# A change to a kernel

A Trainium2 kernel in raw Bass. Each change is traced through the code before it is run; then its result is given, and at the end why.

## The inputs

From the reference program:

~~~python
D_MODEL = 1024
BATCH = 1
SEQ = 256
DEPTH = 1
HEAD_DIM = 64
ROPE_THETA = 500000.0
LN_EPS = 1e-5
NSA_HEADS = 8
NSA_KV_HEADS = 2
CMP_LEN = 32
CMP_STRIDE = 16
CMP_HIDDEN = 128
SEL_BLOCK = 64
SEL_COUNT = 16
WINDOW = 512
NSA_Q_CHUNK = 64
FORCE_BONUS = 1e4
DSA_HEADS = 4
IDX_HEADS = 8
IDX_DIM = 32
DSA_TOPK_MAX = 256
DSA_Q_CHUNK = 128
MEM_HEADS = 4
MEM_LEN = 256
PEER_HEADS = 8
PEER_N_KEYS = 128
PEER_KEY_DIM = 256
PEER_TOPK = 16
PEER_CHUNK = 128
PEER_N_EXPERTS = PEER_N_KEYS * PEER_N_KEYS
DEEPNORM_ALPHA = (2.0 * DEPTH) ** 0.25
DEEPNORM_BETA = (8.0 * DEPTH) ** -0.25
IN_SPLITS = (
    NSA_HEADS * HEAD_DIM,
    6 * NSA_KV_HEADS * HEAD_DIM,
    3 * NSA_HEADS,
    DSA_HEADS * HEAD_DIM,
    2 * HEAD_DIM,
    IDX_HEADS * IDX_DIM,
    IDX_DIM,
    IDX_HEADS,
    MEM_HEADS * HEAD_DIM,
)
IN_WIDTH = sum(IN_SPLITS)
kernel_name = 'hybrid_nsa_dsa_mem_peer_deepnorm'
_drawn_inputs = setup_inputs
def setup_inputs(seed: int = 0) -> dict:
    key = jax.random.key(seed)
    ks = jax.random.split(key, 24)
    f32 = jnp.float32
    d = HEAD_DIM
    nrm = lambda k, shape, s: jax.random.normal(k, shape, f32) * s
    x = nrm(ks[0], (BATCH, SEQ, D_MODEL), 1.0)
    mem = nrm(ks[1], (BATCH, MEM_LEN, D_MODEL), 1.0)
    start = jax.random.randint(ks[2], (BATCH, 1), 0, 2048)
    positions = (start + jnp.arange(SEQ)[None, :]).astype(jnp.int32)
    half = PEER_KEY_DIM // 2
    return {
        'x': x,
        'mem': mem,
        'positions': positions,
        'w_in': nrm(ks[3], (DEPTH, D_MODEL, IN_WIDTH), D_MODEL ** -0.5),
        'nsa_pe_k': nrm(ks[4], (DEPTH, CMP_LEN, d), 0.1),
        'nsa_pe_v': nrm(ks[5], (DEPTH, CMP_LEN, d), 0.1),
        'nsa_cmp_w1_k': nrm(ks[6], (DEPTH, CMP_LEN * d, CMP_HIDDEN), (CMP_LEN * d) ** -0.5),
        'nsa_cmp_w2_k': nrm(ks[7], (DEPTH, CMP_HIDDEN, d), CMP_HIDDEN ** -0.5),
        'nsa_cmp_w1_v': nrm(ks[8], (DEPTH, CMP_LEN * d, CMP_HIDDEN), (CMP_LEN * d) ** -0.5),
        'nsa_cmp_w2_v': nrm(ks[9], (DEPTH, CMP_HIDDEN, d), CMP_HIDDEN ** -0.5),
        'w_mem_kv': nrm(ks[10], (DEPTH, D_MODEL, 2 * MEM_HEADS * d), D_MODEL ** -0.5),
        'w_out': nrm(ks[11], (DEPTH, D_MODEL, D_MODEL), D_MODEL ** -0.5 * DEEPNORM_BETA),
        'ln1_g': 1.0 + nrm(ks[12], (DEPTH, D_MODEL), 0.02),
        'ln1_b': nrm(ks[13], (DEPTH, D_MODEL), 0.02),
        'peer_w_query': nrm(ks[14], (DEPTH, D_MODEL, PEER_HEADS * PEER_KEY_DIM), D_MODEL ** -0.5),
        'peer_sub_keys_1': nrm(ks[15], (DEPTH, PEER_N_KEYS, half), half ** -0.5),
        'peer_sub_keys_2': nrm(ks[16], (DEPTH, PEER_N_KEYS, half), half ** -0.5),
        'peer_u': nrm(ks[17], (DEPTH, PEER_N_EXPERTS, D_MODEL), D_MODEL ** -0.5),
        'peer_v': nrm(ks[18], (DEPTH, PEER_N_EXPERTS, D_MODEL), DEEPNORM_BETA),
        'ln2_g': 1.0 + nrm(ks[19], (DEPTH, D_MODEL), 0.02),
        'ln2_b': nrm(ks[20], (DEPTH, D_MODEL), 0.02),
    }
def setup_inputs(seed=0):
    import zlib
    import numpy as np
    out = dict(_drawn_inputs(seed))
    spreads = {}
    factors = {'nsa_pe_k': 6.483, 'ln2_g': 2.842, 'ln2_b': 2.949}
    for name, (base, spread) in spreads.items():
        noise = np.random.default_rng([zlib.crc32(name.encode()), seed]).standard_normal(out[name].shape)
        drawn = base * np.exp(spread * noise) if base else spread * noise
        out[name] = jnp.asarray(drawn.astype(out[name].dtype))
    for name, factor in factors.items():
        out[name] = (out[name] * factor).astype(out[name].dtype)
    return out
~~~

## The kernel

This version passes the check below. Parts that the changes do not touch are left out, as marked.

~~~python
from contextlib import ExitStack
from itertools import chain
import numpy as np
import concourse.bass as bass
import concourse.mybir as mybir
F32 = mybir.dt.float32
F32R = mybir.dt.float32r
I32 = mybir.dt.int32
U32 = mybir.dt.uint32
ALU = mybir.AluOpType
ACT = mybir.ActivationFunctionType
AX_X = mybir.AxisListType.X
P = 128
D = 1024
S = 256
T = S // P
KD = D // P
# ... lines 18 to 20 left out
NC = (S - CMP_LEN) // CMP_STRIDE + 1
LP = CMP_LEN * HD // P
MEM = 256
TOPK_DSA = min(256, S // 4)
IDX_H, IDX_D = 8, 32
PH = 8
NK = 128
TK = 16
ALPHA = 2.0 ** 0.25
EPS = 1e-5
NEG = -1e38
# ... lines 32 to 42 stand in the diff
GB = 3
# ... lines 44 to 51 stand in the diff
C_IQ, C_IK = 1216, 1472
C_VC, C_VS, C_VW, C_VD, C_GATE, C_IW = 1504, 1632, 1760, 1888, 1952, 1976
C_ALL = 1984
# ... lines 55 to 93 left out
A_X = A_TT + SLOTS * S
A_PT = A_X + 1024
A_CX = A_PT + 1024
A_RT = A_CX + 1728
A_H = A_RT + 960
A_MQ = A_H + T * C_ALL
A_WMQ = A_MQ + 1536
MEM_PART = (1, 1, 0, 0, 2, 2)
A_ALL = 32768
assert A_WMQ + KD * 256 == A_ALL
A_WOUT = 0
A_RING = KD * D
RING = 7
A_XT1 = 16384
A_S1 = A_XT1 + 1024
A_EX = A_S1 + 2048
A_R = A_EX + 1024
A_EQ = A_R + 1472
# ... lines 112 to 117 stand in the diff
         + [(1, kind, g, hs) for kind in ("sel", "win") for hs in PAIRS for g in range(2)]
         + [(0, "mem", 0, EVEN), (0, "mem", 0, ODD)]
         + [(1, "dsa", 0, EVEN), (1, "dsa", 0, ODD), (1, "mem", 0, EVEN), (1, "mem", 0, ODD)])
NU = len(UNITS)
FIRST1 = 6
MEM0 = 14
DSA1 = 16
TURNS = ([("u", 0), ("u", 1), ("u", 2), ("u", 3), ("u", 4), ("u", 5), ("u", 6), ("u", 7),
# ... lines 126 to 132 stand in the diff
        def sb(name, shape, dt=F32):
            return ctx.enter_context(nc.sbuf_tensor(name, shape, dt))
        def sem(name):
            return ctx.enter_context(nc.semaphore(name))
# ... lines 137 to 140 left out
        lo = nc.alloc_sbuf_tensor_at("lo", [P, VR, 1024], F32R, offset=slab_at)
        hi = nc.alloc_sbuf_tensor_at("hi", [P, VH, 1024], F32R, offset=slab_at + 4 * 8320)
        hi_raw = slab[:, 8320:12416].rearrange("p (b n) -> p b n", b=VH)
        x1hl = nc.alloc_sbuf_tensor_at("x1hl", [P, KD, 2, S], F32R, offset=slab_at + 4 * 12416)
        xs_at = nc.sbuf_base
        xs = sb("xs", [P, T, D])
        ahl_at = nc.sbuf_base
        ahl_raw = sb("ahl_raw", [P, 1024])
        ahl = nc.alloc_sbuf_tensor_at("ahl", [P, 2, 2, S], F32R, offset=ahl_at)
        gel = sb("gel", [P, 2, S])
        hot2 = nc.alloc_sbuf_tensor_at("hot2", [P, 2, 4, P], F32R, offset=ahl_at)
        pair = nc.alloc_sbuf_tensor_at("pair", [P, 2, 4, 2, P], F32R, offset=slab_at + 4 * 4096)
# ... lines 153 to 157 left out
        ps = ctx.enter_context(nc.psum_tensor("ps", [P, 8, 512], F32))
        def ar(at, n):
            return arena[:, at:at + n]
# ... lines 161 to 164 left out
        def small(n):
            at[0] += n
            assert at[0] <= 8320 - 6144 - K_ALL
# ... lines 168 to 183 left out
        gcoef = small(16)
        pe_sb = small(2 * LP).rearrange("p (a l) -> p a l", a=2)
        assert at[0] <= 8320 - 6144 - K_ALL - 4 * S
# ... lines 187 to 193 stand in the diff
        w_t = ar(A_WIN, KD * C_ALL).rearrange("p (k n) -> p k n", k=KD)
        arena_at = slab_at - 4 * A_ALL
        w_lo = nc.alloc_sbuf_tensor_at("w_lo", [P, KD, C_ALL], F32R, offset=arena_at)
        w_hi = {1: nc.alloc_sbuf_tensor_at("w_hi1", [P, KD, 512], F32R, offset=slab_at),
                2: nc.alloc_sbuf_tensor_at("w_hi2", [P, KD, 512], F32R, offset=slab_at + 4 * 8320),
                3: nc.alloc_sbuf_tensor_at("w_hi3", [P, KD, CHUNKS[3][1]], F32R, offset=arena_at + 4 * A_MQ)}
        xT_hi = nc.alloc_sbuf_tensor_at("xT_hi", [P, KD, S], F32R, offset=slab_at + 4 * 4096)
# ... lines 201 to 206 stand in the diff
        rawf = slab[:, 0:4096]
        w_mk = rawf[:, 0:2048].rearrange("p (k n) -> p k n", k=KD)
        w_mv = rawf[:, 2048:4096].rearrange("p (k n) -> p k n", k=KD)
        oT = [rawf[:, 1024 * t:1024 * (t + 1)] for t in range(T)]
        sc = [(rawf[:, 2048:4096] if t == 0 else ar(A_S1, 2048)).rearrange("p (b n) -> p b n", b=2 * PH)
# ... lines 212 to 218 left out
        rt = ar(A_RT, 960)
        flat = ar(A_RT, 960).rearrange("p (a l g b) -> p a l g b", a=2, l=LP, g=2)
        TT = ar(A_TT, SLOTS * S).rearrange("p (s t) -> p s t", s=SLOTS)
        xb = [ar(A_X, 512), ar(A_X + 512, 512), ar(A_X2, 512)]
        PT = ar(A_PT, 1024).rearrange("p (b n) -> p b n", b=2)
        rl = [ar(A_PT, 1024).rearrange("p (i a s) -> p i a s", i=4, a=2),
              ar(A_RING + 5 * 1024, 2048).rearrange("p (i a s) -> p i a s", i=4, a=2)]
        ocs = [oh[:, 1 - t, :, :, :].rearrange("p a b c -> p (a b c)") for t in range(T)]
        ghk = ar(A_CX, 32)
        ghv = ar(A_CX + 32, 256).rearrange("p (g j b) -> p g j b", g=2, j=4)
        vbd = ar(A_CX + 288, 512).rearrange("p (g j n) -> p g j n", g=2, j=4)
        pc = ar(A_CX + 800, 120).rearrange("p (h b) -> p h b", h=8)
        pcp = ar(A_CX + 920, 256).rearrange("p (h b) -> p h b", h=8)
        pcT = ar(A_CX + 1176, 512).rearrange("p (t g s) -> p t g s", t=T, g=2)
# ... lines 233 to 235 left out
        x1T = [ar(A_XT0, 1024).rearrange("p (k t) -> p k t", k=KD), ar(A_XT1, 1024).rearrange("p (k t) -> p k t", k=KD)]
        V = ar(A_V, 512).rearrange("p (t b k) -> p t b k", t=T, b=2 * PH)
        IX = ar(A_V + 512, 512).bitcast(U32).rearrange("p (t b k) -> p t b k", t=T, b=2 * PH)
        IF = ar(A_R, 256).rearrange("p (b k) -> p b k", b=2 * PH)
        cand = ar(A_R + 256, PH * NCAND).rearrange("p (h c) -> p h c", h=PH)
        cande = ar(A_R + 656, PH * NCAND).rearrange("p (h c) -> p h c", h=PH)
        tv = ar(A_R + 1056, 128).rearrange("p (h k) -> p h k", h=PH)
        ti = ar(A_R + 1184, 128).bitcast(U32).rearrange("p (h k) -> p h k", h=PH)
        tf = ar(A_R + 1312, 128).rearrange("p (h k) -> p h k", h=PH)
        gs = ar(A_R + 1440, 16)
        ex = ar(A_EX, 768).rearrange("p (t a s) -> p t a s", t=T, a=3)
        te = ar(A_EX + 768, 256).rearrange("p (t h k) -> p t h k", t=T, h=PH)
        eq = [ar(A_EQ, PH * HK * NLEAD), ar(A_EQ + PH * HK * NLEAD, PH * HK * NCAND)]
        assert A_END <= A_WMQ
        G = arena[:, :].rearrange("p (c t) -> p c t", c=NK)
        ln2_sb = ar(0, 2048).rearrange("p (a n) -> p a n", a=2)
        a_tail = nc.alloc_sbuf_tensor_at("a_tail", [P, NT, 2, S], F32R, offset=slab_at - 4 * (A_ALL - 2048))
        bnst = ar(4096, T * 12).rearrange("p (t a n) -> p t a n", t=T, a=2)
        mean2 = ar(4096 + 12 * T, T * 2).rearrange("p (t n) -> p t n", t=T)
        l_const, l_pos, l_pe, l_x = sem("l_const"), sem("l_pos"), sem("l_pe"), sem("l_x")
        l_mT, l_wmk, l_wmv, l_wmq = (sem(n) for n in ("l_mT", "l_wmk", "l_wmv", "l_wmq"))
        l_w = [sem(f"l_wtok{n}") for n in range(len(CHUNKS))]
# ... lines 258 to 264 stand in the diff
        x_hi, x_lo, wt_hi, wt_lo = sem("x_hi"), sem("x_lo"), sem("wt_hi"), sem("wt_lo")
        pe_memp, mem_saved = sem("pe_memp"), sem("mem_saved")
# ... lines 267 to 277 left out
        pe_pT, pT_saved, pe_pv = sem("pe_pT"), sem("pT_saved"), sem("pe_pv")
        nsa_scaled, pair_scaled, pe_mix = sem("nsa_scaled"), sem("pair_scaled"), sem("pe_mix")
        var1, root1 = sem("var1"), sem("root1")
# ... lines 281 to 286 stand in the diff
        pool_first, pool_hot = sem("pool_first"), sem("pool_hot")
        act_dist = sem("act_dist")
# ... lines 289 to 305 left out
        def last_of(t, k):
            return max(u for u in range(NU) if UNITS[u][0] == t and UNITS[u][1] == k)
        def nth(*event):
            return TURNS.index(event)
        def gate_banks(g):
            return slice(2 + 2 * (g % GB), 4 + 2 * (g % GB))
        def gated_by(c):
            return 4 * sum(at_ <= c for at_ in GROUP_AT)
# ... lines 314 to 316 left out
        def u_rest_of(c):
            b = c % UR
# ... lines 319 to 324 stand in the diff
            return (3, 2, 0, 1)[c % VH]
        block = ctx.enter_context(nc.Block())
        @block.sync
        def _(sp):
            for k in range(0, KD, 2):
                sp.dma_start(xT_sb[:, k:k + 2, :], xT[:, k:k + 2, :]).then_inc(l_first[k // 2], 16)
                sp.dma_start(w_t[:, k:k + 2, 0:512], w_tok[:, k:k + 2, 0:512]).then_inc(l_first[k // 2], 16)
            for k in range(0, KD, 2):
                sp.dma_start(w_t[:, k:k + 2, 512:1024], w_tok[:, k:k + 2, 512:1024]).then_inc(l_second[k // 2], 16)
            for n, (c0, w) in list(enumerate(CHUNKS))[2:]:
                sp.dma_start(w_t[:, :, c0:c0 + w], w_tok[:, :, c0:c0 + w]).then_inc(l_w[n], 16)
            sp.dma_start(memT_sb, memT).then_inc(l_mT, 16)
            sp.wait_ge(pe_proj, T * len(CHUNKS) - 2)
            sp.dma_start(w_mk, w_memk).then_inc(l_wmk, 16)
            sp.dma_start(w_mv, w_memv).then_inc(l_wmv, 16)
            sp.wait_ge(pe_proj, T * len(CHUNKS) - 1)
            sp.dma_start(w1[:, 0], w1k).then_inc(l_w1, 16)
            sp.dma_start(w1[:, 1], w1v).then_inc(l_w1, 16)
            sp.wait_ge(pe_proj, T * len(CHUNKS))
# ... lines 344 to 353 stand in the diff
                sp.dma_start(u_raw(c), uT[c]).then_inc(u_in[c % UR], 16)
            for j in range(RING - 2):
                load_query(j)
            sp.wait_ge(pe_hid, 2)
            sp.dma_start(ln_sb, ln1.partition_broadcast(P)).then_inc(l_ln1, 16)
            sp.wait_ge(idx_read, 16)
            for j in range(RING - 2, RING):
# ... lines 361 to 379 stand in the diff
                if c == 0:
                    sp.wait_ge(pe_g, GN)
                elif c == 2:
                    sp.wait_ge(pre_gated, GN)
                elif 4 <= c < VR:
                    sp.wait_ge(pe_h, (NK - 2, NK - 1, NK, NK - 4)[c - 4])
                elif c >= VR:
                    sp.wait_ge(pe_y, c - VR + 1)
                sp.dma_start(raw[:, v_slot(c), :], pv[c]).then_inc(v_in[c % VR], 16)
            for t in range(T):
                for half in range(2):
                    cs = slice(half * 512, (half + 1) * 512)
                    sp.wait_ge(y_ready, 2 * t + half + 1)
                    sp.dma_start(out[t * P:(t + 1) * P, cs], xs[:, t, cs]).then_inc(stored, 16)
            sp.wait_ge(stored, 32 * T)
        @block.gpsimd
        def _(pool):
# ... lines 397 to 401 left out
            pool.dma_start(subk_sb, subk).then_inc(l_sk, 16)
            def onehots(g):
# ... lines 404 to 407 left out
                    if q == POOL_FIRST[-1]:
                        ins.then_inc(pool_first, 1)
# ... lines 410 to 415 stand in the diff
                                        ).then_inc(u_lo_pool, 1)
            pool.wait_ge(table_ready, 1)
            for g in range(GN):
# ... lines 419 to 422 left out
        def _(pe):
            def mm(o, lhsT, rhs, start, stop):
                return nc.tensor.matmul(o, lhsT, rhs, start=start, stop=stop, skip_group_check=True)
            def advance(work, n):
                for _ in range(n):
                    next(work, None)
            def project_first():
                for k in range(KD):
                    if k % 2 == 0:
                        pe.wait_ge(l_first[k // 2], 32)
                    for t in range(T):
                        last = mm(ps[:, 4 + t, :], xT_sb[:, k, t * P:(t + 1) * P], w_t[:, k, 0:512], k == 0, k == KD - 1)
                        if k == KD - 1:
                            last.then_inc(pe_proj, 1)
            def project(i0, i1):
                for i in range(i0, i1):
# ... lines 439 to 447 left out
                    for k in range(KD):
# ... lines 449 to 451 left out
                        ts = slice(t * P, (t + 1) * P)
                        products = ((xT_hi[:, k, ts], w_hi[n][:, k, :]), (xT_lo[:, k, ts], w_hi[n][:, k, :]),
                                    (xT_hi[:, k, ts], w_lo[:, k, c0:c0 + w]))
                        for m, ops in enumerate(products):
                            last = mm(ps[:, 4 + i % 2, 0:w], *ops, k == 0 and m == 0, k == KD - 1 and m == 2)
# ... lines 457 to 594 left out
            def turn(u):
# ... lines 596 to 598 left out
                pe.wait_ge(pT_saved, nth("u", u))
                for b in range(n):
                    last = nc.tensor.transpose(ps[:, 2, b * P:(b + 1) * P], xb[u % 3][:, b * P:(b + 1) * P], ident)
                last.then_inc(pe_pT, 1)
            def outputs(u):
                t, k, g, heads = UNITS[u]
                nb = width(t, k) // P
                pe.wait_ge(pT_saved, nth("u", u) + 1)
# ... lines 607 to 612 left out
                for i, j in enumerate(heads):
                    for b in range(nb):
                        if k == "sel":
                            v = h[:, b, C_VS + g * HD:C_VS + (g + 1) * HD]
                        elif k == "win":
                            v = h[:, b, C_VW + g * HD:C_VW + (g + 1) * HD]
                        elif k == "dsa":
# ... lines 620 to 624 left out
                        else:
                            c0 = (0 if k == "dsa" else S) + j * HD
# ... lines 627 to 629 left out
                        last = mm(o, PT[:, u % 2, n * P:(n + 1) * P], v, first, True)
                last.then_inc(pe_pv, 1)
            def turn_out(t, part):
                if part == 0:
# ... lines 634 to 636 left out
                pe.wait_ge(pT_saved, nth("o", t, part))
                for i in range(4):
                    last = nc.tensor.transpose(ps[:, 2, i * P:(i + 1) * P],
                                               ocs[t][:, (4 * part + i) * P:(4 * part + i + 1) * P], ident)
                last.then_inc(pe_pT, 1)
            def mix(t):
# ... lines 643 to 646 left out
                else:
                    pe.wait_ge(exp_done, NU)
                for part in parts:
                    pe.wait_ge(pT_saved, nth("o", t, part) + 1)
                    for half in range(2):
                        for k in range(4 * part, 4 * part + 4):
                            first, final = (part, k % 4) == (parts[0], 0), (part, k % 4) == (parts[1], 3)
                            last = mm(ps[:, 4 * (1 - t) + half, :], oT[t][:, k * P:(k + 1) * P],
# ... lines 655 to 658 left out
            def turn_x1(t):
# ... lines 660 to 662 left out
                pe.wait_ge(pT_saved, nth("x", t, 0))
                for part in range(2):
                    for i in range(4):
# ... lines 666 to 692 stand in the diff
            project_first()
            for _ in project(2, DONE[0]):
                pass
# ... lines 696 to 801 left out
            advance(mix1, 8)
            turn_out(1, 1)
# ... lines 804 to 814 stand in the diff
                else:
                    pe.wait_ge(u_lo, c + 1 - pool_lows(c))
                if c >= 2:
                    pe.wait_ge(gelu_done, c - 1)
                for k in range(KD):
                    ks = slice(k * P, (k + 1) * P)
                    ws = ((hi[:, c % UH, ks], 0), (hi[:, c % UH, ks], 1), (u_rest_of(c)[:, ks], 0))
                    for m, (w, part) in enumerate(ws):
                        last = mm(ps[:, c % 2, 0:S], w, x1hl[:, k, part, :], k == 0 and m == 0,
# ... lines 824 to 831 left out
            def gates(g):
# ... lines 833 to 838 left out
                for q in range(4):
                    last = mm(banks[:, q // 2, (q % 2) * S:(q % 2 + 1) * S], hot2[:, g % 2, q, :],
                              pair[:, g % 2, q, :, :].rearrange("p a n -> p (a n)"), q % 2 == 0, True)
                last.then_inc(pe_g, 1)
            pe.wait_ge(x1_split, 4)
            for c in range(NK):
                if c == NTURN:
                    turn_routes()
                for g in range(GN):
                    if GROUP_AT[g] == c:
                        gates(g)
                expert_in(c)
            def expert_out(c):
# ... lines 852 to 854 left out
                for t in range(T):
                    for m, (part, v) in enumerate(((0, vh), (0, vl), (1, vh))):
                        for half in range(2):
                            last = mm(ps[:, 4 + 2 * t + half, :], ahl[:, c % 2, part, t * P:(t + 1) * P],
                                      v[:, half * 512:(half + 1) * 512], c == 0 and m == 0, c == NK - 1 and m == 2)
                last.then_inc(pe_y, 1)
            pe.wait_ge(pre_gated, GN)
            for c in range(NK - NT):
                expert_out(c)
            for t, halves in ((0, (0, 1)), (1, (0,)), (1, (1,))):
                for c in range(NK - NT, NK):
# ... lines 866 to 868 left out
                    for m, (part, v) in enumerate(((0, vh), (0, vl), (1, vh))):
                        for half in halves:
                            last = mm(ps[:, 4 + 2 * t + half, :], at_[:, part, :], v[:, half * 512:(half + 1) * 512],
# ... lines 872 to 874 left out
        def _(act):
# ... lines 876 to 878 left out
            def save_projection(t, n):
# ... lines 880 to 882 left out
                nc.scalar.copy(h[:, t, c0:c0 + w], ps[:, 4 + i % 2, 0:w]).then_inc(h_saved, 1)
# ... lines 884 to 887 left out
            def save_memory(m):
                act.wait_ge(pe_memp, m + 1)
                nc.scalar.copy(mq[:, MEM_PART[m], m % 2, :], ps[:, 4 + m % 2, 0:S]).then_inc(mem_saved, 1)
            def save_tokens(t, q):
                act.wait_ge(pe_tr, t * 4 + q + 1)
                v = ps[:, q if t == 0 else 3, :].rearrange("p (s n) -> p s n", s=4)
                if q < 3:
                    nc.scalar.copy(TT[:, 4 * q:4 * q + 4, t * P:(t + 1) * P], v).then_inc(tr_saved, 1)
                else:
                    nc.scalar.copy(TT[0:64, 12:16, t * P:(t + 1) * P], v[0:64])
                    if t == 0:
                        nc.scalar.copy(TT[64:128, 12:16, 0:P - 1], v[64:128, :, 1:P]).then_inc(tr_saved, 1)
                    else:
                        nc.scalar.copy(TT[64:128, 12:16, P - 1:2 * P - 1], v[64:128]).then_inc(tr_saved, 1)
# ... lines 902 to 918 left out
            def save_cmp(t):
                act.wait_ge(pe_cT, t + 1)
                nc.scalar.copy(pcT[:, t, :, :], ps[:, 3, 256:512].rearrange("p (g s) -> p g s", g=2)
# ... lines 922 to 932 left out
            def save_turn(u):
                t, k, g, heads = UNITS[u]
                n = len(heads) * width(t, k)
                act.wait_ge(pe_pT, nth("u", u) + 1)
                if u >= 2:
                    act.wait_ge(pe_pv, u - 1)
                nc.scalar.copy(PT[:, u % 2, 0:n], ps[:, 2, 0:n]).then_inc(pT_saved, 1)
            def save_out_turn(t, part):
                act.wait_ge(pe_pT, nth("o", t, part) + 1)
                nc.scalar.copy(oT[t][:, part * 512:(part + 1) * 512], ps[:, 2, :]).then_inc(pT_saved, 1)
# ... lines 943 to 945 left out
            def save_x1_turn(t):
                for part in range(2):
# ... lines 948 to 963 stand in the diff
                    act.wait_ge(pe_h, c - UH + 1)
                nc.scalar.copy(hi[:, c % UH, :], u_raw(c)).then_inc(u_hi, 1)
            def split_tokens(t):
# ... lines 967 to 969 left out
                ts = slice(t * P, (t + 1) * P)
                nc.scalar.copy(xT_hi[:, :, ts], xT_sb[:, :, ts]).then_inc(x_hi, 1)
            def split_chunk(n):
# ... lines 973 to 975 left out
                for k in range(0, KD, 2):
                    if n == 1:
                        act.wait_ge(l_second[k // 2], 16)
                    nc.scalar.copy(w_hi[n][:, k:k + 2, :], w_t[:, k:k + 2, c0:c0 + w]).then_inc(wt_hi, 1)
# ... lines 980 to 1058 left out
            save_cmp(1)
            save_turn(19)
            save_out_turn(1, 0)
# ... lines 1062 to 1076 stand in the diff
                if n:
                    if c >= N0 + 2:
                        act.wait_ge(gated, c - N0 - 1)
                    ins = nc.scalar.activation(gel[:, c % 2, 0:n], ps[:, c % 2, 0:n], ACT.Gelu)
                if n < S:
                    ins = nc.scalar.activation(arena[:, c * S + n:(c + 1) * S], ps[:, c % 2, n:S], ACT.Gelu)
# ... lines 1083 to 1087 left out
            def save_routes():
                for t in range(T):
                    act.wait_ge(pe_rT, t + 1)
                    nc.scalar.copy(tbl[:, t * P:(t + 1) * P, 0:3].rearrange("p t a -> p a t"),
                                   ps[:, 2 + t, 0:3 * P].rearrange("p (a n) -> p a n", a=3)).then_inc(rT_saved, 1)
            def pairs(g):
# ... lines 1094 to 1098 left out
                before = sum(len(ACT_HOT[i % len(ACT_HOT)]) for i in range(g))
# ... lines 1100 to 1105 left out
                for n, (o, code) in enumerate(hots):
                    act.wait_ge(act_dist, before + n + 1)
                    nc.scalar.activation(o, o.bitcast(F32), ACT.Relu, scale=-1.0, bias=1.0)
                for n, q in enumerate(ACT_PAIR):
# ... lines 1110 to 1113 left out
            def save_low(g):
# ... lines 1115 to 1117 left out
                nc.scalar.copy(low[:, g % 2], ps[:, gate_banks(g), :].rearrange("p b (q a c) -> p a c (b q)", q=2, a=2)[:, 0]
                               ).then_inc(low_saved, 1)
            def v_split(c):
# ... lines 1121 to 1125 left out
                nc.scalar.copy(hi[:, v_hi_slot(c), :], raw[:, v_slot(c), :]).then_inc(v_hi, 1)
            for c in range(NK):
                gelu(c)
                if c + UH == NROUTE - 1:
                    route_exp()
                if c == NTURN - 1:
                    save_routes()
                if c == NTURN:
                    pairs(0)
                for g in range(GN):
                    if GROUP_AT[g] == c + 1:
                        save_low(g)
                for g in range(1, GN):
# ... lines 1139 to 1152 left out
        def _(dve):
# ... lines 1154 to 1193 left out
            def rest_tokens(t):
                dve.wait_ge(x_hi, t + 1)
                ts = slice(t * P, (t + 1) * P)
                v.tensor_tensor(xT_lo[:, :, ts], xT_sb[:, :, ts], xT_hi[:, :, ts].bitcast(F32), ALU.subtract).then_inc(x_lo, 1)
            def rest_chunk(n):
                c0, w = CHUNKS[n]
                for k in range(0, KD, 2):
                    dve.wait_ge(wt_hi, 4 * (n - 1) + k // 2 + 1)
                    v.tensor_tensor(w_lo[:, k:k + 2, c0:c0 + w], w_t[:, k:k + 2, c0:c0 + w],
                                    w_hi[n][:, k:k + 2, :].bitcast(F32), ALU.subtract).then_inc(wt_lo, 1)
# ... lines 1204 to 1315 left out
            def maxima(u):
# ... lines 1317 to 1319 left out
                if u >= 3:
                    dve.wait_ge(pe_pT, nth("u", u - 3) + 1)
# ... lines 1322 to 1324 left out
                else:
                    bias = dbias[:, t, 0:w] if k == "dsa" else kc[:, K_TRI + S - w:K_TRI + S]
# ... lines 1327 to 1332 left out
            def weights(t, k):
                dve.wait_ge(exp_done, last_of(t, k) + 1)
                c = {"sel": slice(0, 8), "win": slice(8, 16), "mem": slice(16, 24)}[k]
# ... lines 1336 to 1340 left out
            def scale_selected(t):
                dve.wait_ge(pe_pv, last_of(t, "sel") + 1)
# ... lines 1343 to 1347 left out
            def add_window(t):
                dve.wait_ge(pe_pv, last_of(t, "win") + 1)
                dve.wait_ge(nsa_scaled, 2 * t + 1)
                for hh in range(8):
                    cs = slice(hh * HD, (hh + 1) * HD)
# ... lines 1353 to 1360 left out
            def scale_pair(t):
                dve.wait_ge(pe_pv, last_of(t, "mem") + 1)
# ... lines 1363 to 1365 left out
            def norm_sum(t):
                for half in range(2):
                    cs = slice(half * 512, (half + 1) * 512)
# ... lines 1369 to 1375 left out
            def norm_centre(t):
                dve.wait_ge(var1, t + 1)
                for half in range(2):
                    cs = slice(half * 512, (half + 1) * 512)
                    did(v.scalar_tensor_tensor(out=xs[:, t, cs], in0=xs[:, t, cs], scalar=mean1[:, t, 0:1],
                                               in1=ln_sb[:, 0, cs], op0=ALU.subtract, op1=ALU.mult))
            def norm_scale(t):
# ... lines 1383 to 1385 left out
                for half in range(2):
                    cs = slice(half * 512, (half + 1) * 512)
# ... lines 1388 to 1399 stand in the diff
                    c = filled[0]
                    if c not in POOL_LOW:
                        dve.wait_ge(u_hi, c + 1)
                        v.tensor_tensor(u_rest_of(c), u_raw(c), hi[:, c % UH, :].bitcast(F32), ALU.subtract).then_inc(u_lo, 1)
                    filled[0] += 1
            steps = [0]
            def pace():
                steps[0] += 1
                while filled[0] < NROUTE and FILL_AT[filled[0]] == steps[0]:
                    fill()
            def top16(jobs):
                for o in (0, 8):
                    for vals, _, s in jobs:
# ... lines 1413 to 1418 left out
                    if o == 0:
                        settle()
                        for vals, _, s in jobs:
                            did(v.match_replace(s, vals[:, 0:8], s, TAKEN))
# ... lines 1423 to 1429 stand in the diff
            index_sum(0)
            maxima(0)
# ... lines 1432 to 1494 left out
            norm_scale(0)
            dve.wait_ge(l_x, 32)
# ... lines 1497 to 1504 stand in the diff
                settle()
                i1 = IF.rearrange("p (h a) k -> p h a k", a=2)[:, :, 0, :]
# ... lines 1507 to 1511 left out
                for r0, r, c0, c1, at0 in RUNS:
                    c = c1 - c0
                    sl = slice(at0, at0 + r * c)
                    for o, a1, a2 in ((cand, v1, v2), (cande, i1, i2)):
                        did(v.tensor_tensor(o[:, :, sl].rearrange("p h (r c) -> p h r c", r=r),
                                            a1[:, :, r0:r0 + r].unsqueeze(3).to_broadcast([P, PH, r, c]),
                                            a2[:, :, c0:c1].unsqueeze(2).to_broadcast([P, PH, r, c]), ALU.add))
                    pace()
                settle()
                top16([(tv[:, hh, :], ti[:, hh, :], cand[:, hh, :]) for hh in range(PH)])
                v.tensor_tensor(te[:, t], tv, tv[:, :, 0:1].to_broadcast([P, PH, TK]), ALU.subtract).then_inc(g_shift, 1)
                did(v.tensor_copy(tf, ti))
                settle()
                for part, h0, h1 in ((0, 0, PH), (1, 0, PH // 2), (1, PH // 2, PH)):
                    nh, n = h1 - h0, NCAND if part else NLEAD
                    eqh = eq[part][:, h0 * HK * n:h1 * HK * n].rearrange("p (h k c) -> p h k c", h=nh, k=HK)
                    tfp = tf[:, h0:h1, part * HK:(part + 1) * HK]
# ... lines 1529 to 1544 left out
                did(v.tensor_scalar(ex[:, t, 0, :], ex[:, t, 0, :], -MAGIC, None, ALU.add))
                settle()
                did(v.scalar_tensor_tensor(out=ex[:, t, 1, :], in0=ex[:, t, 0, :], scalar=-float(NK), in1=tfl,
# ... lines 1548 to 1560 stand in the diff
                dve.wait_ge(g_exp, t + 1)
                did(v.tensor_reduce(gs[:, 0:PH], te[:, t], AX_X, ALU.add))
                settle()
                did(v.reciprocal(gs[:, PH:2 * PH], gs[:, 0:PH]))
                settle()
                v.tensor_tensor(ex[:, t, 2, :].rearrange("p (h k) -> p h k", h=PH), te[:, t],
                                gs[:, PH:2 * PH].unsqueeze(2).to_broadcast([P, PH, TK]), ALU.mult
                                ).then_inc(route_ready, 1)
            def tables():
# ... lines 1570 to 1572 left out
                v.tensor_tensor(tbl[:, :, 2], tbl[:, :, 2], tbl[:, :, 3], ALU.subtract).then_inc(table_ready, 1)
                dve.wait_ge(table_ready, 1)
            def onehots(g):
                if g >= 2:
                    dve.wait_ge(pe_g, g - 1)
                for q in DVE_PAIR:
                    for part in range(2):
                        ins = v.tensor_scalar(pair[:, g % 2, q, part, :], iota, tbl[:, 4 * g + q, 0:1],
                                              tbl[:, 4 * g + q, 2 + part:3 + part], ALU.is_equal, ALU.mult)
                ins.then_inc(dve_hot, 1)
            def gate_group(g):
                k = GROUP_AT[g]
# ... lines 1585 to 1593 left out
            def block_gate(c):
# ... lines 1595 to 1597 left out
                a = arena[:, c * S:c * S + n]
                v.tensor_tensor(a, gel[:, c % 2, 0:n], a, ALU.mult).then_inc(gated, 1)
            assert filled[0] == NROUTE and steps[0] >= FILL_AT[-1]
            while filled[0] < N0 - 1:
# ... lines 1602 to 1606 left out
            assert filled[0] == N0 + 1
            def v_rest(c):
                dve.wait_ge(v_hi, c + 1)
                v.tensor_tensor(lo[:, v_slot(c), :], raw[:, v_slot(c), :], hi[:, v_hi_slot(c), :].bitcast(F32),
                                ALU.subtract).then_inc(v_lo, 1)
            def a_split(c):
                if c == 0:
                    dve.wait_ge(pre_gated, GN)
                if c >= N0:
                    dve.wait_ge(gated, c - N0 + 1)
                if 2 <= c < NK - NT:
                    dve.wait_ge(pe_y, c - 1)
                a = arena[:, c * S:(c + 1) * S]
# ... lines 1620 to 1622 left out
                v.tensor_tensor(o[:, 1, :], a, o[:, 0, :].bitcast(F32), ALU.subtract).then_inc(a_lo, 1)
# ... lines 1624 to 1663 left out
def kernel(**inputs):
# ... lines 1665 to 1677 left out
    wq = a["peer_w_query"][0]
# ... lines 1679 to 1703 left out
~~~

## The check

Each version is built for the chip and then run in the instruction-level simulator with its race detector on. The run must end, and the outputs must be finite and agree with the reference within bounds. A version can fail by a data race, a semaphore race, a deadlock, NaN or inf, wrong values, a read of memory that it has not written, or a refusal by the build. The simulator fills memory that was never written with NaN and refuses most reads of bytes that still belong to an earlier tile.

## Change 1, to the kernel above

~~~diff
--- before.py
+++ after.py
@@ -32,11 +32,11 @@
 TAKEN = -3e38
 TWO_PI = (6.28125, 0.0019350051879882812, 2 * np.pi - 6.28125 - 0.0019350051879882812)
 PI_IN = 3.1415925
-N0 = 33
-NROUTE = 29
-NTURN = 30
-FILL_AT = (54, 55, 57, 66, 68, 68, 76, 79, 79, 86, 89, 89, 97, 99, 99, 106, 109, 109, 119, 120, 120, 123, 124,
-           124, 127, 128, 129, 130, 131,)
+N0 = 36
+NROUTE = 32
+NTURN = 33
+FILL_AT = (59, 61, 72, 73, 74, 74, 77, 78, 78, 81, 82, 82, 85, 86, 86, 93, 96, 96, 103, 106, 106, 119, 120,
+           120, 123, 124, 124, 127, 128, 128, 130, 131,)
 GN = S // 4
 UR, UH = 5, 3
 VR, VH = 8, 4
@@ -44,8 +44,8 @@
 DVE_PAIR, ACT_PAIR = (0, 1), (2, 3)
 POOL_FIRST = (2, 3)
 ACT_HOT = ((0,), ())
-POOL_LOW = range(5, 26, 3)
-GROUP_AT = [N0 + g * (123 - N0) // 63 for g in range(GN)]
+POOL_LOW = range(5, 32, 3)
+GROUP_AT = [N0 + g * (125 - N0) // 63 for g in range(GN)]
 NT = 4
 MAGIC = 1.5 * 2 ** 23
 C_NQ, C_KC, C_KS, C_KW, C_DQ, C_KD = 0, 512, 640, 768, 896, 1152
@@ -112,6 +112,13 @@
 A_END = A_EQ + PH * HK * (NLEAD + NCAND)
 A_XT0 = A_WMQ
 A_V = A_ALL - 1024
+ALONE = 5
+A_WQH, WQH = A_EQ, 5
+A_MORE, MORE = A_WQH + WQH * D, 3
+assert A_MORE + MORE * D <= A_WMQ
+STEPS = ([(0, j) for j in range(ALONE)] + [(T, j) for j in range(ALONE, 2 * PH)]
+         + [(1, j) for j in range(ALONE)])
+SCORED = [(t, j) for who, j in STEPS for t in range(T) if who in (t, T)]
 ALL4, PAIRS, EVEN, ODD = (0, 1, 2, 3), ((0, 1), (2, 3)), (0, 2), (1, 3)
 UNITS = ([(0, kind, g, ALL4) for kind in ("sel", "win") for g in range(2)]
          + [(0, "dsa", 0, EVEN), (0, "dsa", 0, ODD)]
@@ -126,7 +133,7 @@
           ("u", 8), ("u", 9), ("u", 10), ("u", 11), ("u", 12), ("u", 13), ("u", 14), ("u", 15),
           ("o", 0, 0), ("o", 0, 1), ("u", 16), ("u", 17), ("u", 18), ("u", 19), ("o", 1, 0), ("o", 1, 1)]
          + [("x", 0, 0), ("x", 0, 1), ("x", 1, 0), ("x", 1, 1)])
-FIRST_HI = (22, 23, 26)
+FIRST_HI = (18, 19, 21)
 def peer_layer_kernel(nc, x, xT, memT, positions, w_tok, w_memq, w_memk, w_memv, w1k, w1v, w2k, w2v, peT,
                       w_out, ln1, wq, subk, uT, pv, ln2, consts, out):
     with ExitStack() as ctx:
@@ -187,7 +194,7 @@
         tbl = slab[:, 8320 - 4 * S:8320].rearrange("p (t a) -> p t a", a=4)
         w2k_sb = gel[:, 1, 0:P]
         w2v_sb = gel[:, 1, P:P + HD]
-        qT = gel[:, 0, :].rearrange("p (b t) -> p b t", b=2)
+        qT = gel
         subk_sb = slab[:, 8320 - 2 * P:8320].rearrange("p (a n) -> p a n", a=2)
         low = slab[:, 6144 + P:6144 + P + 8 * P].rearrange("p (b c q) -> p b c q", b=2, q=4)
         dup = ahl_raw[:, 0:768]
@@ -201,6 +208,10 @@
         xT_lo = nc.alloc_sbuf_tensor_at("xT_lo", [P, KD, S], F32R, offset=xs_at)
         w_mq = ar(A_WMQ, KD * 256).rearrange("p (k n) -> p k n", k=KD)
         w_o = ar(A_WOUT, KD * D).rearrange("p (k n) -> p k n", k=KD)
+        ring_lo = nc.alloc_sbuf_tensor_at("ring_lo", [P, RING, 1024], F32R, offset=arena_at + 4 * A_RING)
+        more = ar(A_MORE, MORE * 1024).rearrange("p (b n) -> p b n", b=MORE)
+        more_lo = nc.alloc_sbuf_tensor_at("more_lo", [P, MORE, 1024], F32R, offset=arena_at + 4 * A_MORE)
+        wq_hi = nc.alloc_sbuf_tensor_at("wq_hi", [P, WQH, 1024], F32R, offset=arena_at + 4 * A_WQH)
         ring = ar(A_RING, RING * 1024).rearrange("p (b n) -> p b n", b=RING)
         h = ar(A_H, T * C_ALL).rearrange("p (t n) -> p t n", t=T)
         mq = ar(A_MQ, 1536).rearrange("p (a b s) -> p a b s", a=3, b=2)
@@ -258,7 +269,7 @@
         l_first = [sem(f"l_first{k}") for k in range(KD // 2)]
         l_second = [sem(f"l_second{k}") for k in range(KD // 2)]
         l_w1, l_w2, l_wo, l_ln1 = sem("l_w1"), sem("l_w2"), sem("l_wo"), sem("l_ln1")
-        l_ring = [sem(f"l_ring{b}") for b in range(RING)]
+        l_ring = [sem(f"l_ring{b}") for b in range(RING + MORE)]
         l_sk, l_ln2 = sem("l_sk"), sem("l_ln2")
         warm_zero = sem("warm_zero")
         pe_proj, h_saved = sem("pe_proj"), sem("h_saved")
@@ -281,6 +292,7 @@
         x1_ready, x1_split = sem("x1_ready"), sem("x1_split")
         pe_q, q_saved, pe_sk, sk_saved = sem("pe_q"), sem("q_saved"), sem("pe_sk"), sem("sk_saved")
         topped = sem("topped")
+        q_hi, q_lo, x1_kept = sem("q_hi"), sem("q_lo"), sem("x1_kept")
         g_shift, g_exp, route_ready = sem("g_shift"), sem("g_exp"), sem("route_ready")
         pe_rT, rT_saved = sem("pe_rT"), sem("rT_saved")
         table_ready = sem("table_ready")
@@ -319,6 +331,14 @@
             return lo[:, b, :] if b < 4 else hi[:, 3, :]
         def pool_lows(c):
             return sum(b <= c for b in POOL_LOW)
+        def query_raw(n):
+            b = n % (RING + MORE)
+            return ring[:, b, :] if b < RING else more[:, b - RING, :]
+        def query_low(n):
+            b = n % (RING + MORE)
+            return ring_lo[:, b, :] if b < RING else more_lo[:, b - RING, :]
+        def query_here(n):
+            return l_ring[n % (RING + MORE)], (n // (RING + MORE) + 1) * 16
         def v_slot(c):
             return (c + 4) % VR
         def v_hi_slot(c):
@@ -344,10 +364,12 @@
             sp.dma_start(w_mq, w_memq).then_inc(l_wmq, 16)
             sp.dma_start(xs[:, 0, :], x[:, 0, :]).then_inc(l_x, 16)
             sp.dma_start(w_o, w_out).then_inc(l_wo, 16)
-            def load_query(j):
-                if j >= RING:
-                    sp.wait_ge(pe_q, j - RING + 1)
-                sp.dma_start(ring[:, j % RING, :], wq[j % (2 * PH)]).then_inc(l_ring[j % RING], 16)
+            def load_query(n):
+                if n >= RING + MORE:
+                    sp.wait_ge(pe_q, n - RING - MORE + 1)
+                elif n >= RING:
+                    sp.wait_ge(pe_pv, NU)
+                sp.dma_start(query_raw(n), wq[STEPS[n][1]]).then_inc(query_here(n)[0], 16)
             def load_u(c):
                 if c >= UR:
                     sp.wait_ge(pe_h, c - UR + 1)
@@ -361,19 +383,17 @@
                 load_query(j)
             sp.wait_ge(neg_ready, last_of(1, "dsa") + 1)
             sp.dma_start(xs[:, 1, :], x[:, 1, :]).then_inc(l_x, 16)
-            for j in range(RING, 22):
-                load_query(j)
+            for n in range(RING, len(STEPS) - 4):
+                load_query(n)
             sp.wait_ge(pe_mix, 2 * T)
             sp.wait_ge(x1_ready, 2)
             for c in (0, 1, 4):
                 load_u(c)
-            for j in range(22, 28):
-                load_query(j)
+            for n in range(len(STEPS) - 4, len(STEPS)):
+                load_query(n)
             sp.wait_ge(topped, 1)
             for c in (2, 3):
                 load_u(c)
-            for j in range(28, 4 * PH):
-                load_query(j)
             for c in range(UR, NK):
                 load_u(c)
             for c in range(NK):
@@ -410,6 +430,10 @@
                 for q in [q for q in range(4) if q not in ACT_HOT[g % len(ACT_HOT)]]:
                     ins = nc.gpsimd.tensor_scalar(hot2[:, g % 2, q, :], iota, tbl[:, 4 * g + q, 1:2], None, ALU.is_equal)
                 ins.then_inc(pool_hot, 1)
+            for n in range(ALONE, 2 * PH):
+                pool.wait_ge(q_hi, n - ALONE + 1)
+                nc.gpsimd.tensor_tensor(query_low(n), query_raw(n),
+                                        wq_hi[:, n % WQH, :].bitcast(F32), ALU.subtract).then_inc(q_lo, 1)
             for c in POOL_LOW:
                 pool.wait_ge(u_hi, c + 1)
                 nc.gpsimd.tensor_tensor(u_rest_of(c), u_raw(c), hi[:, c % UH, :].bitcast(F32), ALU.subtract
@@ -666,27 +690,41 @@
                         last = nc.tensor.transpose(ps[:, 6 + part, i * P:(i + 1) * P],
                                                    xs[:, t, (4 * part + i) * P:(4 * part + i + 1) * P], ident)
                     last.then_inc(pe_pT, 1)
-            def subkey_scores(j):
-                pe.wait_ge(q_saved, j + 1)
-                if j >= 1:
-                    pe.wait_ge(sk_saved, j)
-                mm(ps[:, 3, 0:P], qT[:, j % 2, :], subk_sb[:, j % 2, :], True, True).then_inc(pe_sk, 1)
-            def query(j):
-                t = j // (2 * PH)
-                if j == 0:
+            def subkey_scores(n):
+                who, j = STEPS[n]
+                pe.wait_ge(q_saved, n + 1)
+                if n >= 1:
+                    pe.wait_ge(sk_saved, sum(2 if w == T else 1 for w, _ in STEPS[:n]))
+                for i in range(2 if who == T else 1):
+                    last = mm(ps[:, 3, i * P:(i + 1) * P], qT[:, n % 2, i * P:(i + 1) * P], subk_sb[:, j % 2, :], True, True)
+                last.then_inc(pe_sk, 1)
+            def query(n):
+                who, j = STEPS[n]
+                if n == 0:
                     pe.wait_ge(l_sk, 16)
                     pe.wait_ge(cmp_added, T)
-                if j % (2 * PH) == 0:
-                    pe.wait_ge(pT_saved, nth("x", t, 1) + 1)
-                pe.wait_ge(l_ring[j % RING], (j // RING + 1) * 16)
-                if j >= 2:
-                    pe.wait_ge(q_saved, j - 1)
+                    pe.wait_ge(pT_saved, nth("x", 0, 1) + 1)
+                if n == ALONE:
+                    pe.wait_ge(x1_split, 2 * T)
+                if n == 2 * PH:
+                    pe.wait_ge(x1_kept, 2)
+                pe.wait_ge(*query_here(n))
+                if who == T:
+                    pe.wait_ge(q_lo, n - ALONE + 1)
+                if n >= 2:
+                    pe.wait_ge(q_saved, n - 1)
+                w, w_high, w_low = query_raw(n), wq_hi[:, n % WQH, :], query_low(n)
                 for k in range(KD):
-                    last = mm(ps[:, 4 + j % 2, 0:P], ring[:, j % RING, k * P:(k + 1) * P], x1T[t][:, k, :],
-                              k == 0, k == KD - 1)
+                    ks = slice(k * P, (k + 1) * P)
+                    if who < T:
+                        last = mm(ps[:, 4 + n % 2, 0:P], w[:, ks], x1T[who][:, k, :], k == 0, k == KD - 1)
+                    else:
+                        for m, (a, part) in enumerate(((w_high, 0), (w_high, 1), (w_low, 0))):
+                            last = mm(ps[:, 4 + n % 2, 0:S], a[:, ks], x1hl[:, k, part, :], k == 0 and m == 0,
+                                      k == KD - 1 and m == 2)
                 last.then_inc(pe_q, 1)
-                if j >= 1:
-                    subkey_scores(j - 1)
+                if n >= 1:
+                    subkey_scores(n - 1)
             pe.wait_ge(warm_zero, 1)
             for _ in range(3):
                 mm(ps[:, 6, :], xb[0][:, 0:P], xb[0], True, True)
@@ -804,11 +842,11 @@
             advance(mix1, 4)
             turn_x1(0)
             advance(mix1, 4)
-            for j in range(4 * PH):
-                if j == 2 * PH - 2:
+            for n in range(len(STEPS)):
+                if n == ALONE - 1:
                     turn_x1(1)
-                query(j)
-            subkey_scores(4 * PH - 1)
+                query(n)
+            subkey_scores(len(STEPS) - 1)
             def expert_in(c):
                 if c in POOL_LOW:
                     pe.wait_ge(u_lo_pool, pool_lows(c))
@@ -948,16 +986,36 @@
                     act.wait_ge(pe_pT, nth("x", t, part) + 1)
                     nc.scalar.copy(x1T[t][:, 4 * part:4 * part + 4, :],
                                    ps[:, 6 + part, :].rearrange("p (k n) -> p k n", k=4)).then_inc(pT_saved, 1)
-            def save_scores(j):
-                act.wait_ge(pe_sk, j + 1)
-                nc.scalar.copy(sc[j // (2 * PH)][:, j % (2 * PH), :], ps[:, 3, 0:P]).then_inc(sk_saved, 1)
-            def save_query(j):
-                act.wait_ge(pe_q, j + 1)
-                if j >= 2:
-                    act.wait_ge(pe_sk, j - 1)
-                nc.scalar.copy(qT[:, j % 2, :], ps[:, 4 + j % 2, 0:P]).then_inc(q_saved, 1)
-                if j >= 1:
-                    save_scores(j - 1)
+            def high_x1():
+                for part in range(2):
+                    act.wait_ge(pe_pT, nth("x", 1, part) + 1)
+                    nc.scalar.copy(x1hl[:, 4 * part:4 * part + 4, 0, P:S],
+                                   ps[:, 6 + part, :].rearrange("p (k n) -> p k n", k=4)).then_inc(pT_saved, 1)
+            def keep_x1():
+                for part in range(2):
+                    act.wait_ge(x1_split, 3 + part)
+                    nc.scalar.copy(x1T[1][:, 4 * part:4 * part + 4, :],
+                                   ps[:, 6 + part, :].rearrange("p (k n) -> p k n", k=4)).then_inc(x1_kept, 1)
+            def split_query(n):
+                act.wait_ge(*query_here(n))
+                if n == ALONE:
+                    act.wait_ge(pe_pv, NU)
+                if n >= ALONE + WQH:
+                    act.wait_ge(pe_q, n - WQH + 1)
+                nc.scalar.copy(wq_hi[:, n % WQH, :], query_raw(n)).then_inc(q_hi, 1)
+            def save_scores(n):
+                who, j = STEPS[n]
+                act.wait_ge(pe_sk, n + 1)
+                for i, t in enumerate((0, 1) if who == T else (who,)):
+                    nc.scalar.copy(sc[t][:, j, :], ps[:, 3, i * P:(i + 1) * P]).then_inc(sk_saved, 1)
+            def save_query(n):
+                act.wait_ge(pe_q, n + 1)
+                if n >= 2:
+                    act.wait_ge(pe_sk, n - 1)
+                w = S if STEPS[n][0] == T else P
+                nc.scalar.copy(qT[:, n % 2, 0:w], ps[:, 4 + n % 2, 0:w]).then_inc(q_saved, 1)
+                if n >= 1:
+                    save_scores(n - 1)
             def u_split(c):
                 act.wait_ge(u_in[c % UR], (c // UR + 1) * 16)
                 if c >= UH:
@@ -1062,15 +1120,22 @@
             save_out_turn(1, 1)
             root(0)
             save_x1_turn(0)
-            for j in range(4 * PH):
-                if j == 2:
+            for n in range(ALONE, ALONE + WQH):
+                split_query(n)
+            for n in range(len(STEPS)):
+                if n in FIRST_HI:
+                    u_split(FIRST_HI.index(n))
+                save_query(n)
+                if n == 0:
                     root(1)
-                if j == 2 * PH - 2:
-                    save_x1_turn(1)
-                if j in FIRST_HI:
-                    u_split(FIRST_HI.index(j))
-                save_query(j)
-            save_scores(4 * PH - 1)
+                if n == ALONE - 2:
+                    high_x1()
+                    keep_x1()
+                if ALONE + WQH <= n + WQH < 2 * PH:
+                    split_query(n + WQH)
+            save_scores(len(STEPS) - 1)
+            if len(STEPS) in FIRST_HI:
+                u_split(2)
             def gelu(c):
                 act.wait_ge(pe_h, c + 1)
                 n = gated_by(c)
@@ -1388,12 +1453,18 @@
                     ins = v.scalar_tensor_tensor(out=xs[:, t, cs], in0=xs[:, t, cs], scalar=lnst[:, t, 5:6],
                                                  in1=ln_sb[:, 1, cs], op0=ALU.mult, op1=ALU.add)
                 ins.then_inc(x1_ready, 1)
-            def split_x1(t):
-                dve.wait_ge(pT_saved, nth("x", t, 1) + 1)
-                a = x1hl[:, :, :, t * P:(t + 1) * P]
-                v.tensor_copy(a[:, :, 0, :], x1T[t]).then_inc(x1_split, 1)
-                dve.wait_ge(x1_split, 2 * t + 1)
-                v.tensor_tensor(a[:, :, 1, :], x1T[t], a[:, :, 0, :].bitcast(F32), ALU.subtract).then_inc(x1_split, 1)
+            def split_x1():
+                dve.wait_ge(pT_saved, nth("x", 0, 1) + 1)
+                a = x1hl[:, :, :, 0:P]
+                v.tensor_copy(a[:, :, 0, :], x1T[0]).then_inc(x1_split, 1)
+                dve.wait_ge(x1_split, 1)
+                v.tensor_tensor(a[:, :, 1, :], x1T[0], a[:, :, 0, :].bitcast(F32), ALU.subtract).then_inc(x1_split, 1)
+            def low_x1():
+                for part in range(2):
+                    ks = slice(4 * part, 4 * part + 4)
+                    dve.wait_ge(pT_saved, nth("x", 1, part) + 1)
+                    v.tensor_tensor(x1hl[:, ks, 1, P:S], ps[:, 6 + part, :].rearrange("p (k n) -> p k n", k=4),
+                                    x1hl[:, ks, 0, P:S].bitcast(F32), ALU.subtract).then_inc(x1_split, 1)
             filled = [0]
             def fill(n=1):
                 for _ in range(n):
@@ -1423,7 +1494,7 @@
                         pace()
                     settle()
             def subkey_tops(t, b):
-                dve.wait_ge(sk_saved, 2 * PH * t + b + 2)
+                dve.wait_ge(sk_saved, max(SCORED.index((t, i)) for i in (b, b + 1)) + 1)
                 top16([(V[:, t, i, :], IX[:, t, i, :], sc[t][:, i, :]) for i in (b, b + 1)])
             dve.wait_ge(trig, 2)
             rope(0)
@@ -1497,8 +1568,9 @@
             norm_sum(1)
             norm_centre(1)
             norm_scale(1)
-            split_x1(0)
-            for b in range(0, 10, 2):
+            split_x1()
+            low_x1()
+            for b in range(0, ALONE, 2):
                 subkey_tops(0, b)
             def route(t):
                 did(v.tensor_copy(IF, IX[:, t, :, :]))
@@ -1548,13 +1620,14 @@
                                            op0=ALU.mult, op1=ALU.add))
                 pace()
                 settle()
-            for b in range(10, 2 * PH, 2):
+            for b in range(ALONE + ALONE % 2, 2 * PH, 2):
                 subkey_tops(0, b)
-            split_x1(1)
+                if b + 2 < 2 * PH:
+                    subkey_tops(1, b)
             settle()
             v.tensor_scalar(lnst[:, 0, 6:7], lnst[:, 0, 7:8], 0.0, None, ALU.add).then_inc(topped, 1)
             route(0)
-            for b in range(0, 2 * PH, 2):
+            for b in (2 * PH - 2, *range(0, ALONE, 2)):
                 subkey_tops(1, b)
             route(1)
             for t in range(T):
~~~

### Trace

1. Hunks in order.
 - Constants: `N0` 33 to 36, `NROUTE` 29 to 32, `NTURN` 30 to 33, `FILL_AT`, `POOL_LOW` (7 to 9 blocks), `GROUP_AT` end 123 to 125.
 - `STEPS`, `SCORED`, `A_WQH`, `A_MORE`; `FIRST_HI`.
 - `qT = gel`; aliases `ring_lo`, `more`, `more_lo`, `wq_hi`.
 - Semaphores: three more `l_ring`, plus `q_hi`, `q_lo`, `x1_kept`. Helpers `query_raw`, `query_low`, `query_here`.
 - SP: `load_query` and its order. Pool: in-place low parts.
 - PE: `subkey_scores`, `query`, main loop (banks 3, 4, 5).
 - ACT: `high_x1`, `keep_x1`, `split_query`, the savers, main loop.
 - DVE: `split_x1`, `low_x1`, order of `subkey_tops` and routes.

2. Counts. `STEPS` has 5 + 11 + 5 = 21 entries. `SCORED` has 5 + 22 + 5 = 32. `FILL_AT` has 23 + 9 = 32 entries, equal to `NROUTE`, and its last is 131 as before. There are still 16 top calls and two routes, so the final assert sees the same number of paces.

3. Space. `A_WMQ` = 32768 - 2048 = 30720. `A_MQ` = 29184, `A_H` = 25216, `A_RT` = 24256, `A_CX` = 22528, `A_PT` = 21504, `A_X` = 20480. `A_R` = 20480 and `A_EQ` = 21952. `wq_hi` is 21952..27072 and `more` 27072..30144, below 30720. The assert holds, and no SBUF is added.

4. Does `eq` overlap `more` while queries 17..19 use it? `cand` holds 400 words for 8 heads, so `NCAND` = 50. The two parts of `tf` cover 16 ranks, so `HK` = 8. `NLEAD` is left out; overlap needs `NLEAD` above 30, while the leading 8 of a 16 by 16 sorted sum need 20 candidates. With 20, `A_END` = 26432. As for `wq_hi`, `route(0)` follows `subkey_tops(0, 14)`, which waits for (0, 15): index 25, count 26, thus `pe_sk` 16. `subkey_scores(15)` is issued after query 16's matmuls, and the Trainium skill (TensorE) states that matmuls complete in program order. All reads of `wq_hi` are finished.

5. Loads. n = 0..6 use the old ring. n = 7, 8, 9 wait `pe_pv` 20. n = 10 waits `pe_q` 1, n = 16 waits 7, n = 20 waits 11. Slot n % 10 was last used by query n - 10, so `pe_q` n - 9 is exactly right. Each slot semaphore has one DMA in flight; n = 10 waits for 32 on `l_ring[0]`. Counts close.

6. What lay under `more` and `wq_hi`? `h`, `mq`, `PT` and the compression scratch. PE reads them for scores and outputs, finished by `pe_pv` 20. ACT writes `wq_hi` after `save_x1_turn(0)`, behind the attention outputs. Could DVE still read `h` of t = 1 when SP overwrites it? The body of `weights` is left out; its "sel" and "win" calls wait for exponentials of units 13 and earlier, but their place in the DVE stream is not printed. No printed line shows a late read. This remains a small uncertainty.

7. First split. ACT does `split_query(5..9)` before `save_query(0)`. Can this block? Loads 5..9 need `idx_read`, `neg_ready` and `pe_pv` 20, none of which needs a query. Then at n = 5, `split_query(10)` waits `pe_q` 6 (just seen) and load 10, which needs `pe_q` 1. At n = 10, `split_query(15)` waits `pe_q` 11, and load 15 needs `pe_q` 6. Pool gives `q_lo` n - 4 after `q_hi` n - 4. Query 10 needs `q_lo` 6, available after loop trip 5. No cycle.

8. In-place low part. Pool writes `query_low(n)` over `query_raw(n)` after `q_hi`, so ACT's read is finished. PE multiplies after `q_lo`, then `pe_q` frees the slot for SP. Both SBUF operands are legal for Pool, and every F32R matmul operand is written as F32R by ACT, DVE or Pool. The three products are hi·hi, hi·lo and lo·hi, with start only at k = 0, m = 0.

9. The second x1 turn. PE calls `turn_x1(1)` before query 4; ACT saves it after `save_query(3)`. Its input needs `x1_ready` 2, which needs `root(1)`, issued after `save_query(0)`; its sum needs mix 1, issued before all queries. No wait points back.

10. PSUM collision in banks 6 and 7? The Trainium skill (PSUM) warns that ACT and DVE reads of one bank collide too. ACT copies bank 6, increments, then copies bank 7 while DVE reads bank 6. `keep_x1` part 0 waits `x1_split` 3, after DVE's bank 6 read; part 1 waits 4. Every same-bank pair is ordered. `split_x1` contributes exactly two before these. PE reuses the banks only after `x1_kept` 2 at n = 16.

11. `low_x1` reads `x1hl[..., 0, P:S]` written by ACT: `pT_saved` at `nth("x", 1, part) + 1` covers it. It has one PSUM input, which is legal. Query 5 waits `x1_split` 4, covering both token halves; queries 16..20 read `x1T[1]` after `x1_kept` 2.

12. Banks 3, 4, 5. Query n waits `q_saved` n - 1; `subkey_scores(n)` waits the summed saves, 5 before n = 5 and 27 before n = 16. Two score matmuls with start use disjoint columns and neither accumulates, so clearing the bank's bits is harmless. `qT` now covers `gel[:, 1]`, where `w2k_sb` lay; those are compression weights used earlier on PE. `save_query` waits `pe_sk` n - 1, so `qT` slots are safe.

13. DVE order. Tops for t = 0: 0, 2, 4, then 6..14; for t = 1: 6..12, then 14, 0, 2, 4: each pair once. For (1, 4) the maximum of the indices of 4 and 5 takes the late one. `topped` comes after all t = 0 tops, before u 2 and 3 overwrite `sc[0]`.

14. Could `fill` wait before `topped`? Fill 2 is at pace 72 and needs u 2, loaded after `topped`. Twelve tops precede `topped`. Part of `top16` is left out; five paces each gives 60, below 72 and consistent with the total and the old table's spacing. Fills 0 and 1 at 59 and 61 need only u 0 and 1, split at steps 18 and 19 without DVE.

15. Expert loop. Blocks 26 and 29 join Pool, below `NROUTE`; `pool_lows` adjusts the `u_lo` count. `route_exp` follows block 28, before the split of 31, the old relation. `N0`, `NROUTE` and `NTURN` shift together, so `filled[0] == N0 + 1` keeps its offsets. `GROUP_AT` ends at 125, steps of 1 or 2, and 125 < 128, so all groups issue. Blocks 32..35 write over ring slot 0 after every query is finished.

16. Forecast: nothing printed fails. The riskiest access is DVE and ACT both reading banks 6 and 7, closed by `act.wait_ge(x1_split, 3 + part)`. Residual risk lies in left-out readers of `h` under `more` and in the pace count. A pass is expected.

Verdict before the run: it passes the check (chance of passing: 83 in 100).

### Result

The version passed the check. It also gave the right result on a Trainium2 chip.

## Why change 1 passed

A near version deadlocked:

~~~text
DeadlockException: Deadlock detected!
simulate(): machine quiescent with 27 timeline(s) still parked — deadlock:
  core 0 I-11136: parked on SemWait { wait: SyncWait { sync_type: semaphore, id: 214, ant_name: Some("u_hi"), wait_mode: sem_ge_imm, wait_value: Some(3), wait_reg: None }, receive_overhead_ns: 7 }
  core 0 I-138: parked on SemWait { wait: SyncWait { sync_type: semaphore, id: 183, ant_name: Some("topped"), wait_mode: sem_ge_imm, wait_value: Some(1), wait_reg: None }, receive_overhead_ns: 0 }
[cut]
~~~

From that version to this one (the hunks that bear on the fault; 12 others are left out):

~~~diff
--- before.py
+++ after.py
@@ -33,9 +33,9 @@
 TWO_PI = (6.28125, 0.0019350051879882812, 2 * np.pi - 6.28125 - 0.0019350051879882812)
 PI_IN = 3.1415925
-N0 = 33
-NROUTE = 29
-NTURN = 30
-FILL_AT = (54, 55, 57, 66, 68, 68, 76, 79, 79, 86, 89, 89, 97, 99, 99, 106, 109, 109, 119, 120, 120, 123, 124,
-           124, 127, 128, 129, 130, 131,)
+N0 = 36
+NROUTE = 32
+NTURN = 33
+FILL_AT = (59, 61, 72, 73, 74, 74, 77, 78, 78, 81, 82, 82, 85, 86, 86, 93, 96, 96, 103, 106, 106, 119, 120,
+           120, 123, 124, 124, 127, 128, 128, 130, 131,)
 GN = S // 4
 UR, UH = 5, 3
~~~

The easiest place to break was the wait that `fill` adds to the DVE stream. `fill` for block 2 issues `dve.wait_ge(u_hi, c + 1)`, that is `u_hi` 3. ACT can supply it only after SP loads block 2, and SP does that after `sp.wait_ge(topped, 1)`. The increment of `topped` is on that same DVE stream. So the third entry of `FILL_AT` must be a pace after `topped`.

The change puts twelve `subkey_tops` calls before `topped`: eight for t = 0 and four for t = 1. At five paces each, a number that rests on left-out lines, that is pace 60. The entry 72 lies beyond it; 59 and 61 serve blocks 0 and 1, which are loaded before `topped`.

The near version had the old table, whose third entry is 57; no printed hunk changes the order of the calls, so it presumably had the same twelve before `topped`. DVE would then stop for block 2 inside the twelfth call. The message shows both sides: I-11136 (likely DVE) parked on `u_hi` 3 and I-138 (likely SP) on `topped` 1. The older passing kernel used 57 too, but only eight calls, about 40 paces, came before its `topped`. The rule comes from the code, and the message confirms it.

The trace in hindsight. The forecast was right. Step 14 decided it: it compared pace 72 with twelve calls before `topped` and found that blocks 0 and 1 need no later DVE work (their loads do wait for `x1_ready` 2, which DVE gives before any of these calls). The recount gives 21 steps, 32 scores, 32 fills, `more` ending at 30144 and group 63 at block 125, as written. Step 14's five paces per call was a guess over left-out lines of `top16`; the two runs fit it, since 57 hung and 72 did not. Step 6's doubt over late DVE readers of `h` under `more` is settled for the simulator by the pass. The chip's right result agrees but does not prove the order. Steps 4 and 12 also leaned on left-out lines, for `NLEAD` and for the last use of `w2k_sb`.

To carry over. When a change reorders work on an engine whose waits are placed by a step table, recount the steps before each signal and check that no table entry waits, ahead of that signal, for data loaded only after it.
